# A change to a kernel

A Trainium2 kernel in raw Bass. Each change is traced through the code before it is run; then its result is given, and at the end why.

## The inputs

From the reference program:

~~~python
D_MODEL = 1024
BATCH = 1
SEQ = 256
DEPTH = 2
HEAD_DIM = 64
FOX_HEADS = 4
DIL_HEADS = 4
FOX_W = FOX_HEADS * HEAD_DIM
DIL_W = DIL_HEADS * HEAD_DIM
SSD_HEADS = 8
SSD_HEAD_DIM = 64
SSD_INNER = SSD_HEADS * SSD_HEAD_DIM
SSD_GROUPS = 2
SSD_HPG = SSD_HEADS // SSD_GROUPS
SSD_STATE = 128
SSD_CONV = 4
SSD_CHUNK = 128
SSD_CONV_CH = SSD_INNER + 2 * SSD_GROUPS * SSD_STATE
MIX_WIDTH = FOX_W + DIL_W + SSD_INNER
PROJ_SIZES = (FOX_W, FOX_W, FOX_W, FOX_HEADS, DIL_W, DIL_W, DIL_W, SSD_INNER, SSD_CONV_CH, SSD_HEADS)
IN_PROJ = sum(PROJ_SIZES)
Q_BLOCK = 128
DIL_CONFIGS = ((128, 1), (512, 4), (2048, 16))
ROPE_THETA = 500000.0
ROPE_DIM = HEAD_DIM // 4
MEM_LEN = 256
XA_HEADS = 4
XA_HEAD_DIM = D_MODEL // XA_HEADS
N_GROUPS = 4
EXPERTS_PER_GROUP = 8
N_EXPERTS = N_GROUPS * EXPERTS_PER_GROUP
TOP_K = 2
EXPERT_FF = 512
MOE_BLOCK = 128
EPS = 1e-6
kernel_name = "hybrid_fox_dilated_ssd_hmoe"
~~~

The reference program's inputs, by name, type and shape:

~~~text
x: float32 [1, 256, 1024]
mem: float32 [1, 256, 1024]
norm1_g: float32 [2, 1024]
w_in: float32 [2, 1024, 3084]
fox_fgate_b: float32 [2, 4]
fox_qn_g: float32 [2, 64]
fox_kn_g: float32 [2, 64]
dil_qn_g: float32 [2, 64]
dil_kn_g: float32 [2, 64]
ssd_conv_w: float32 [2, 4, 1024]
ssd_conv_b: float32 [2, 1024]
ssd_dt_bias: float32 [2, 8]
ssd_A_log: float32 [2, 8]
ssd_D: float32 [2, 8]
ssd_norm_g: float32 [2, 512]
w_out: float32 [2, 1024, 1024]
norm2_g: float32 [2, 1024]
mem_norm_g: float32 [2, 1024]
xa_wq: float32 [2, 1024, 1024]
xa_wkv: float32 [2, 1024, 2048]
xa_qn_g: float32 [2, 256]
xa_kn_g: float32 [2, 256]
xa_wo: float32 [2, 1024, 1024]
norm3_g: float32 [2, 1024]
router_wg: float32 [2, 1024, 4]
router_bg: float32 [2, 4]
router_we: float32 [2, 1024, 32]
router_be: float32 [2, 32]
exp_w1: float32 [2, 32, 1024, 512]
exp_w3: float32 [2, 32, 1024, 512]
exp_w2: float32 [2, 32, 512, 1024]
~~~

## The kernel

This version passes the check below. Parts that the changes do not touch are left out, as marked.

~~~python
from contextlib import ExitStack
import concourse.bass as bass
from concourse import mybir
F32 = mybir.dt.float32
I32 = mybir.dt.int32
ALU = mybir.AluOpType
ACT = mybir.ActivationFunctionType
AX = mybir.AxisListType
P = 128
DEPTH, S, D = 2, 256, 1024
NT = S // P
KC = D // P
HD, NH = 64, 4
SH, SP_, SI = 8, 64, 512
XH, XD = 4, 256
NE, FF = 32, 512
QUAD = 4
CAP = P // QUAD
NQ = NE // QUAD
NG, EPG = 4, 8
EPS = 1e-6
BIG = 1e30
C_FQK, C_FV, C_DQK, C_DV, C_Z, C_XBC, C_DT = 0, 512, 772, 1284, 1540, 2052, 3076
T_FV, T_FF, T_DQK, T_DV, T_Z, T_W = 512, 768, 780, 1292, 1548, 2060
ROWS = {}
_o = 0
for _n, _w in (("fox_qn_g", HD), ("fox_kn_g", HD), ("dil_qn_g", HD), ("dil_kn_g", HD), ("xa_qn_g", XD),
               ("xa_kn_g", XD), ("fox_fgate_b", NH), ("ssd_dt_bias", SH), ("ssd_A_log", SH), ("ssd_D", SH),
               ("router_bg", NG), ("router_be", NE)):
    ROWS[_n] = (_o, _w)
    _o += _w
ROWS_W = _o
CONST = {}
_o = 0
for _n, _w in (("ident", P), ("tri", 3 * P), ("causal", 2 * P), ("dilated", 3 * P), ("cos", NT * 8),
               ("sin", NT * 8), ("slots", CAP), ("caps", 8), ("down", NE)):
    CONST[_n] = (_o, _w)
    _o += _w
CONST_W = _o
SLOTS = 6
UNIT = 4096
DENSE = [("fv", 0), ("fqk", 0), ("xbc", 0), ("xbc", 1), ("dqk", 0), ("z0", 0), ("z1", 0), ("dv", 0),
         ("kv", 0), ("kv", 1), ("kv", 2), ("kv", 3), ("w_out", 0), ("w_out", 1), ("wq", 0), ("wq", 1),
         ("wo", 0), ("wo", 1)]
DENSE_TURNS = len(DENSE) // SLOTS
assert DENSE_TURNS * SLOTS == len(DENSE)
MOE_UNITS = 12
MOE_TURNS = MOE_UNITS // SLOTS
SPARE_UNITS = (2, 3, 4, 5)
SHIFT = len(SPARE_UNITS)
HEAD_ORDER = (0, 1, 6, 7, 2, 3, 4, 8, 9, 5, 10, 11)
def moe_slot(n, head):
    if head and n < SLOTS:
        return None if n in SPARE_UNITS else n
    return (n - SHIFT) % SLOTS
LAST_IN_SLOT = [max(n for n in range(MOE_UNITS) if moe_slot(n, False) == s) for s in range(SLOTS)]
SHORT = [MOE_TURNS - sum(moe_slot(n, True) == s for n in range(MOE_UNITS)) for s in range(SLOTS)]
IN_COLS = {"fqk": (C_FQK, 512, 0), "fv": (C_FV, 268, T_FV), "dqk": (C_DQK, 512, T_DQK), "dv": (C_DV, 256, T_DV),
           "z0": (C_Z, 256, T_Z), "z1": (C_Z + 256, 256, T_Z + 256)}
W_FV = C_DQK - C_FV
PROJ_HT = NT * T_W + NT * KC * P
IN_FIRST, IN_THEN = ("fv", "fqk"), ("dqk", "z0", "z1", "dv")
HEADS = [(fam, h) for fam in ("fox", "dil") for h in range(NH)]
BETWEEN = [[("kv", 0, 0)], [("kv", 0, 1)], [("dT", 0), ("dT", 1), ("kT", 0, 0), ("kv", 1, 0)],
           [("kT", 0, 1), ("kv", 1, 1)], [("kT", 1, 0), ("kv", 2, 0)], [("kT", 1, 1), ("kv", 2, 1)],
           [("kv", 3, 0)], [], []]
CROSS = [(t, h) for t in range(NT) for h in range(XH)]
CROSS_BETWEEN = [[("q", 1, 1)], [], [], [("qT", 1, 0), ("qT", 1, 1)], [], [("out2", 0, 0)], [("out2", 1, 0)], [], []]
L_AHEAD = 2
def list_jobs():
    def two(name, t):
        return [(name, t, 0), (name, t, 1)]
    jobs = two("hT1", 0) + two("hT1", 1)
    jobs += [("in", n, t) for n in IN_FIRST for t in range(NT)]
    jobs += [("params",)] + two("memT", 0) + two("memT", 1)
    jobs += [("cum",)] + [("xbc", i) for i in range(4)]
    jobs += two("fT", 0) + two("fT", 1)
    jobs += [("in", n, t) for n in IN_THEN for t in range(NT)]
    for k in range(len(HEADS) + 1):
        if k < len(HEADS):
            jobs += [("s", HEADS[k], t) for t in range(NT)]
        jobs += BETWEEN[k]
        if k == len(HEADS):
            jobs += [("L", h) for h in range(L_AHEAD)]
        if k:
            jobs += [("pT", HEADS[k - 1])]
            if k % 2 == 0:
                jobs += [("o", HEADS[k - 1])]
    jobs += [("xsT", t) for t in range(NT)] + [("cb", g) for g in range(2)]
    jobs += [("y", t) for t in range(NT)] + [("L", h) for h in range(L_AHEAD, SH)]
    jobs += [("kv", 3, 1)] + [("ysT", t) for t in range(NT)]
    jobs += [("out1", 0, 0), ("out1", 1, 0), ("out1", 0, 1)] + two("hT2", 0) + [("out1", 1, 1)]
    jobs += [("q", 0, 0)] + two("hT2", 1) + [("q", 1, 0), ("q", 0, 1)] + two("qT", 0)
    for j in range(len(CROSS) + 1):
        if j < len(CROSS):
            jobs += [("xs", *CROSS[j])]
        jobs += CROSS_BETWEEN[j]
        if j:
            jobs += [("xpT", *CROSS[j - 1]), ("xo", *CROSS[j - 1])]
    jobs += [("out2", 0, 1)] + two("xT", 0) + [("out2", 1, 1), ("router",)] + two("xT", 1)
    return jobs + [("rank",), ("total",)]
NB = 8
def plan_banks():
    place, uses, n, held = {}, [0] * NB, 0, set()
    for job in list_jobs():
        while n % NB in held:
            n += 1
        b = n % NB
        place[job] = (b, uses[b])
        uses[b] += 1
        if job[0] == "y":
            held.add(b)
        if job == ("L", SH - 1):
            held.clear()
        n += 1
    return place, uses
PLACE, USES = plan_banks()
LAST_USE = {"kv": lambda i: ("kv", i, 1), "xbc": lambda i: ("xbc", 2 * i + 1), "w_out": lambda i: ("out1", i, 1),
            "wq": lambda i: ("q", i, 1), "wo": lambda i: ("out2", i, 1)}
N_PARAMS = 4
V_STEPS, A_STEPS, G_STEPS = 97, 2, 19
V_MOE = 1
G_X, G_MEM, G_2 = 0, 1, 2
def last_use(unit):
    kind, i = unit
    return LAST_USE[kind](i) if kind in LAST_USE else ("in", kind, 1)
def trunk(nc, a, out):
    with ExitStack() as ctx:
        def sb(name, shape, dt=F32):
            return ctx.enter_context(nc.sbuf_tensor(name, shape, dt))
        per_layer = {}
        def sem(name, n=0):
            s = ctx.enter_context(nc.semaphore(name))
            per_layer[s] = n
            return s
        def at(s, l, n):
            return l * per_layer[s] + n
        ring = sb("ring", [P, SLOTS, UNIT])
        X = sb("X", [P, NT, D])
        H = sb("H", [P, NT, KC, P])
        proj_ht = sb("proj_ht", [P, PROJ_HT])
        conv_mem = sb("conv_mem", [P, KC * (S + 3) + NT * KC * P])
        keys_values = sb("keys_values", [P, KC * S + NT * D])
        Y = sb("Y", [P, NT, SI])
        fox_ssd = sb("fox_ssd", [P, 2 * NH * S + NT * 2 * NH * (HD + 2) + NT * SI])
        DQT = sb("DQT", [P, 4, S])
        SCO = sb("SCO", [P, 2, NT, S])
        row = sb("row", [P, ROWS_W])
        con = sb("con", [P, CONST_W])
        g_ch = sb("g_ch", [P, 3, KC])
        g3 = sb("g3", [P, DEPTH, KC])
        p_rows = sb("p_rows", [44, P])
        p_ch = sb("p_ch", [P, 44])
        wr = sb("wr", [P, KC, NG + NE])
        ss = sb("ss", [P, 6])
        ssk = sb("ssk", [P, NT, XH])
        ssf = sb("ssf", [P, NT, 16])
        smax = sb("smax", [P, 2, NT])
        ssum = sb("ssum", [P, 2, NT])
        gate_in = sb("gate_in", [P, NT, 12])
        gate_e = sb("gate_e", [P, NT, 12])
        DL = sb("DL", [P, NT, 12])
        DTs = sb("DTs", [P, NT, SH])
        CUM = sb("CUM", [P, NT, 12])
        negA = sb("negA", [P, SH])
        rt = sb("rt", [P, NT, 8])
        rg = sb("rg", [P, NT, 4, NG])
        passes = sb("passes", [P, 2])
        half = sb("half", [P, 16])
        passes_i = sb("passes_i", [P, DEPTH + 1], I32)
        over = sb("over", [P, 8])
        slot_no = sb("slot_no", [P, CAP])
        def view(buf, off, *shape):
            n = 1
            for x in shape:
                n *= x
            v = buf[:, off:off + n]
            if len(shape) == 1:
                return v
            names = "abcd"[:len(shape)]
            return v.rearrange(f"p ({' '.join(names)}) -> p {' '.join(names)}", **dict(zip(names, shape)))
        proj, HT = view(proj_ht, 0, NT * T_W), view(proj_ht, NT * T_W, NT, KC, P)
        XBCp, MT = view(conv_mem, 0, KC * (S + 3)), view(conv_mem, KC * (S + 3), NT, KC, P)
        KT = view(keys_values, 0, KC, S)
        VM = view(keys_values, KC * S, NT, D)
        FQT = view(fox_ssd, 0, 2 * NH, S)
        FQ = view(fox_ssd, 2 * NH * S, NT, 2 * NH, HD + 2)
        XS = view(fox_ssd, 2 * NH * S + NT * 2 * NH * (HD + 2), NT, SI)
        spare = (conv_mem[:, 0:UNIT], fox_ssd[:, 0:UNIT], keys_values[:, :], proj_ht[:, PROJ_HT - UNIT:])
        def ring_view(s, w):
            return view(ring[:, s, :], 0, KC, w)
        fqt_flat = FQT[:, :, :].rearrange("p a b -> p (a b)")
        pt = [proj[:, t * T_W:(t + 1) * T_W] for t in range(NT)]
        mem_raw = view(fqt_flat, 0, NT, D)
        MN = view(XBCp, 0, NT, KC, P)
        xin = view(XBCp, 0, KC, S + 3)
        xc = xin[:, :, 3:]
        mixT = H
        Q_tm = view(proj, 0, NT, D)
        QT = HT
        sq = view(SCO[:, :, :, :].rearrange("p a b c -> p (a b c)"), 0, 1024)
        fq_flat = FQ[:, :, :, :].rearrange("p a b c -> p (a b c)")
        cv = view(fq_flat, 0, 2, S)
        rope = view(fq_flat, 2 * S, 4, 2 * NH, 8)
        K_tm = XS
        dqt_flat = DQT[:, :, :].rearrange("p a b -> p (a b)")
        lg = view(dqt_flat, 0, NT, NG + NE)
        ties = view(dqt_flat, 128, NT, NE)
        em = view(dqt_flat, 192, NT, NE)
        oh = view(dqt_flat, 256, 2, NT, NE)
        gates = view(dqt_flat, 384, NT, NE)
        chosen = view(dqt_flat, 448, NT, NE)
        chosen_flat = view(dqt_flat, 448, NT * NE)
        rank = view(dqt_flat, 512, NT, NE)
        ht_flat = view(proj_ht, NT * T_W, NT * KC * P)
        sig = view(ht_flat, 0, 2, S)
        ve = view(ht_flat, 512, 512)
        Ls = view(ht_flat, 1024, 2, 3 * P)
        Ms = view(fqt_flat, 0, 2, 3 * P)
        CB = view(fqt_flat, 1024, 2, 3 * P)
        Yf = Y[:, :, :].rearrange("p t n -> p (t n)")
        PT = view(Yf, 0, 2, 2 * S)
        XG = view(proj, 0, KC, P)
        SEL = view(proj, 1024, NT, QUAD, CAP)
        SELG = view(proj, 1280, NT, QUAD, CAP)
        SELT = view(proj, 1536, S)
        assert 1792 <= PROJ_HT - UNIT
        HID = view(sq, 0, 4, P)
        HIDT = view(sq, 512, 4, P)
        SIGM = view(Yf, 0, FF)
        YS = XS[:, :, :].rearrange("p t n -> p (t n)")
        def junk(k, t):
            if k == 0:
                return (Yf, sq)[t]
            return H[:, t, :, :].rearrange("p a b -> p (a b)")
        def c_(name, *shape):
            o, w = CONST[name]
            return view(con, o, *(shape or (w,)))
        def r_(name, *shape):
            o, w = ROWS[name]
            return view(row, o, *(shape or (w,)))
        def bc(ap, *shape):
            return ap.unsqueeze(len(ap.shape)).to_broadcast([P, *shape])
        ident, tri = c_("ident"), c_("tri")
        ones = tri[:, P:2 * P]
        bank = [ctx.enter_context(nc.psum_tensor(f"bank{b}", [P, 512], F32)) for b in range(NB)]
        B_GATH, B_SELT, B_UP, B_HIDT, B_DOWN, B_SCAT = (0, 1), 2, (3, 4), 5, (6, 7), (0, 1, 3, 4)
        bank_full = [sem(f"bank_full{b}", USES[b]) for b in range(NB)]
        bank_read = [sem(f"bank_read{b}", USES[b]) for b in range(NB)]
        landed = [sem(f"landed{s}") for s in range(SLOTS)]
        spare_in = [sem(f"spare_in{i}", 16) for i in range(SHIFT)]
        x_in = [sem(f"x_in{t}") for t in range(NT)]
# ... lines 253 to 287 left out
        Y_ready = sem("Y_ready", NT)
        xmax = sem("xmax", 2 * XH)
        xprobs = sem("xprobs", 2 * XH)
        g_shift, g_exp = sem("g_shift", 1), sem("g_exp", 1)
        e_shift, e_exp = sem("e_shift", 1), sem("e_exp", 1)
# ... lines 293 to 307 left out
        def bk(job):
            return bank[PLACE[job][0]]
        def full(job, l):
            b, k = PLACE[job]
            return bank_full[b], at(bank_full[b], l, k + 1)
        def free(job, l):
            b, k = PLACE[job]
            return bank_read[b], at(bank_read[b], l, k + 1)
        def copied(job, l):
            b, k = PLACE[job]
            return bank_read[b], at(bank_read[b], l, k + 2)
        def filled(job):
            return bank_full[PLACE[job][0]]
        def read(job):
            return bank_read[PLACE[job][0]]
        def alone(eng):
            eng.sem_inc(waits_passed, 1)
        def load_passes(eng, l):
            return eng.value_load(passes_i[0:1, bass.ds(l, 1)], min_val=0, max_val=8 * DEPTH)
        def moe_quads(eng, l, quad, head=None, new_pass=None):
            before = load_passes(eng, l)
            if head:
                head(0, before * NQ)
                alone(eng)
            with eng.Fori(1 if head else 0, NQ) as q:
                quad(q, before * NQ + q)
            eng.wait_ge(passes_known, at(passes_known, l, 2))
            alone(eng)
            more = eng.snap(load_passes(eng, l + 1) - before)
            with eng.If(more > 1):
                with eng.Fori(1, more) as ps:
                    if new_pass:
                        new_pass(before + ps)
                    with eng.Fori(0, NQ) as q:
                        quad(q, (before + ps) * NQ + q)
        def landed_by(n, slot, head, l, quads):
            a_layer = DENSE_TURNS - SHORT[slot]
            layers = l * a_layer + DENSE_TURNS if head else (l + 1) * a_layer
            return layers + quads * MOE_TURNS + sum(moe_slot(m, head) == slot for m in range(n + 1))
        block = ctx.enter_context(nc.Block())
        @block.sync
        def _(sp):
            for t in range(NT):
                sp.dma_start(X[:, t, :], a["x"][0, t * P:(t + 1) * P, :]).then_inc(x_in[t], 16)
            sp.dma_start(con[:, :], a["const"]).then_inc(const_in, 16)
            def dense(kind, i, l):
                name = {"kv": "xa_wkv", "wq": "xa_wq", "w_out": "w_out", "wo": "xa_wo"}.get(kind, "w_in")
                c0, w, _ = IN_COLS.get(kind, (C_XBC if kind == "xbc" else 0, 512, 0))
                w = W_FV if kind == "fv" else w
                rows = "a (c p) n -> p (a c) n" if kind in ("w_out", "wo") else "a (p c) n -> p (a c) n"
                v = a[name][bass.ds(l, 1)].rearrange(rows, c=KC)
                return w, v[:, :, c0 + i * 512:c0 + i * 512 + w]
            with sp.Fori(0, DEPTH) as l:
                sp.wait_ge(passes_known, at(passes_known, l, 1))
                quads_before = sp.snap(load_passes(sp, l) * NQ)
                for n, (kind, i) in enumerate(DENSE):
                    if n < SLOTS:
                        sp.wait_ge(units_used, quads_before * MOE_UNITS + LAST_IN_SLOT[n] + 1)
                        alone(sp)
                    else:
                        sp.wait_ge(*full(last_use(DENSE[n - SLOTS]), l))
                        alone(sp)
                    w, src = dense(kind, i, l)
                    if kind == "fv":
                        place = ring_view(n % SLOTS, IN_COLS["fv"][1])
                        dt = a["w_in"][bass.ds(l, 1)].rearrange("a (p c) n -> p (a c) n", c=KC)[:, :, C_DT:C_DT + SH]
                        sp.dma_start(place[:, :, w:], dt).then_inc(dt_in, 16)
                    else:
                        place = ring_view(n % SLOTS, w)
                    sp.dma_start(place[:, :, 0:w], src).then_inc(landed[n % SLOTS], 16)
                def quad(q, quads, head=False):
                    for n in HEAD_ORDER if head else range(MOE_UNITS):
                        name, i = ("exp_w1", "exp_w3", "exp_w2")[n // 4], n % 4
                        w = a[name][bass.ds(l, 1)].rearrange("a e k n -> (a e) k n")[bass.ds(q * QUAD, QUAD)]
                        if name == "exp_w2":
                            src = w.rearrange("e (p c) n -> p e c n", c=4)[:, :, i, :]
                        else:
                            src = w.rearrange("e (p c) n -> p e (c n)", c=KC)[:, :, i * 1024:(i + 1) * 1024]
                        slot = moe_slot(n, head)
                        if slot is None:
                            i = SPARE_UNITS.index(n)
                            sp.wait_ge(*full((("kv", 3, 1), ("ysT", NT - 1), ("xo", 1, XH - 1), ("router",))[i], l))
                            alone(sp)
                            sp.dma_start(spare[i].rearrange("p (e n) -> p e n", e=QUAD), src).then_inc(spare_in[i], 16)
                            continue
                        if head and n < SLOTS + SHIFT:
                            sp.wait_ge(*full(last_use(DENSE[len(DENSE) - SLOTS + slot]), l))
                            alone(sp)
                        elif head:
                            sp.wait_ge(units_used, quads * MOE_UNITS + MOE_UNITS + slot + 1)
                        else:
                            sp.wait_ge(units_used, quads * MOE_UNITS + SLOTS + n + 1)
                        sp.dma_start(ring[:, slot, :].rearrange("p (e n) -> p e n", e=QUAD), src
                                     ).then_inc(landed[slot], 16)
                moe_quads(sp, l, quad, head=lambda q, quads: quad(q, quads, head=True))
            tiles_added = sp.snap(load_passes(sp, DEPTH) * (NQ * NT))
            for t in range(NT):
                sp.wait_ge(x_added, tiles_added + t + 3 - NT)
                alone(sp)
                sp.dma_start(out[0, t * P:(t + 1) * P, :], X[:, t, :]).then_inc(x_out, 16)
            sp.wait_ge(x_out, 16 * NT)
        def small_loads(eng, l):
            def load(dst, src, done):
                eng.dma_start(dst, src).then_inc(done, 16)
            load(g_ch[:, :, :], a["gains"][bass.ds(l, 1)].rearrange("a p (i c) -> (a p) i c", c=KC), params_in)
            load(p_rows[:, :], a["chan"][bass.ds(l, 1)].rearrange("a k p -> (a k) p"), params_in)
            load(row[:, :], a["rows"][bass.ds(l, 1)].to_broadcast([P, ROWS_W]), params_in)
            load(wr[:, :, :], a["router"][bass.ds(l, 1)].rearrange("a p (c n) -> (a p) c n", c=KC), params_in)
        def load_mem(eng):
            eng.dma_start(mem_raw, a["mem"][0].rearrange("(t p) d -> p t d", p=P)).then_inc(mem_in, 16)
        @block.gpsimd
        def _(pool):
            nc.gpsimd.memset(half[:, :], -0.5).then_inc(half_set, 1)
            pool.wait_ge(half_set, 1)
            with pool.Fori(0, DEPTH) as l:
                steps = [0]
                def rsqrt(ap, n, ready, k, done):
                    pool.wait_ge(ready, at(ready, l, k))
                    alone(pool)
                    nc.gpsimd.tensor_scalar(ap, ap, 1.0 / n, EPS, ALU.mult, ALU.add).then_inc(g_step, 1)
                    steps[0] += 1
                    pool.wait_ge(g_step, at(g_step, l, steps[0]))
                    nc.gpsimd.tensor_tensor(ap, ap, half[:, 0:ap.free_size()], ALU.pow).then_inc(done, 1)
                for t in range(NT):
                    rsqrt(ss[:, 2 + t:3 + t], D, x_ss, t + 1, x_rs)
                rsqrt(ss[:, 0:2], D, mem_ss, 1, mem_rs)
                for i in range(2):
                    for t in range(NT):
# ... lines 436 to 449 left out
        def _(act):
# ... lines 451 to 456 left out
            with act.Fori(0, DEPTH) as l:
                steps = [0]
                def link(ins):
                    steps[0] += 1
                    ins.then_inc(a_step, 1)
                    act.wait_ge(a_step, at(a_step, l, steps[0]))
                def copy_out(job, dst, src):
                    act.wait_ge(*full(job, l))
                    nc.scalar.copy(dst, src).then_inc(read(job), 1)
                def square_x(k, t):
                    nc.scalar.activation(junk(k, t), X[:, t, :], ACT.Square,
                                         accum_out=ss[:, 2 + t:3 + t]).then_inc(x_ss, 1)
                def norm_x(k, t):
                    act.wait_ge(x_rs, at(x_rs, l, NT * k + t + 1))
                    nc.scalar.activation(H[:, t], X[:, t, :].rearrange("p (q c) -> p c q", c=KC), ACT.Copy,
                                         scale=ss[:, 2 + t:3 + t]).then_inc(H_ready, 1)
# ... lines 473 to 490 left out
                def copy_in(n):
                    for t in range(NT):
                        _, w, dst = IN_COLS[n]
                        copy_out(("in", n, t), pt[t][:, dst:dst + w], bk(("in", n, t))[:, 0:w])
                def square_heads(n, buf):
                    for t in range(NT):
                        act.wait_ge(*copied(("in", n, t), l))
                        nc.scalar.activation(buf[:, t * 512:(t + 1) * 512], pt[t][:, IN_COLS[n][2]:IN_COLS[n][2] + 512],
                                             ACT.Square).then_inc(fd_sq, 1)
# ... lines 500 to 519 left out
                def exp_scores(k):
                    for t in range(NT):
                        act.wait_ge(scores, at(scores, l, 2 * k + t + 1))
                        w = (t + 1) * P
                        nc.scalar.activation(SCO[:, k % 2, t, 0:w], SCO[:, k % 2, t, 0:w], ACT.Exp,
                                             bias=smax[:, k % 2, t:t + 1], accum_out=ssum[:, k % 2, t:t + 1]
                                             ).then_inc(exps, 1)
                def take_kv(n, t):
                    job = ("kv", n, t)
                    if n >= 2:
                        return copy_out(job, VM[:, t, (n - 2) * 512:(n - 1) * 512], bk(job)[:, :])
                    if n == 1:
                        act.wait_ge(*full(("kT", 0, t), l))
                    copy_out(job, K_tm[:, t, :], bk(job)[:, :])
                    act.wait_ge(*copied(job, l))
# ... lines 535 to 539 left out
                for k in range(len(HEADS) + 1):
                    if k < KC:
                        if k >= 2:
                            act.wait_ge(conv_gated, at(conv_gated, l, k - 1))
                        else:
                            act.wait_ge(*full(("fT", 1, 1), l))
                            act.wait_ge(*copied(("params",), l))
                        act.wait_ge(*copied(("xbc", k // 2), l))
# ... lines 548 to 554 left out
                    for job in BETWEEN[k]:
                        if job[0] == "dT":
                            t = job[1]
                            copy_out(job, DQT[:, :, t * P:(t + 1) * P],
                                     bk(job)[:, :].rearrange("p (c s) -> p c s", c=4))
                        elif job[0] == "kv":
                            take_kv(*job[1:])
                    if k:
# ... lines 563 to 567 left out
                for h in range(SH):
                    if h == 1:
                        for t in range(NT):
                            job = ("xsT", t)
                            act.wait_ge(*full(job, l))
                            nc.scalar.mul(XS[:, t, :], bk(job)[:, :], 0.5).then_inc(read(job), 1)
                    if h in (2, 3):
# ... lines 575 to 584 left out
                def copy_q(n, t):
                    copy_out(("q", n, t), Q_tm[:, t, n * 512:(n + 1) * 512], bk(("q", n, t))[:, :])
                def square_q(t):
                    act.wait_ge(*copied(("q", 0, t), l))
                    act.wait_ge(*copied(("q", 1, t), l))
                    for h in range(XH):
                        part = slice(h * XD, (h + 1) * XD)
                        last = nc.scalar.activation(junk(1, t)[:, part], Q_tm[:, t, part], ACT.Square,
                                                    accum_out=ssk[:, t, h:h + 1])
                    last.then_inc(q_ss, 1)
# ... lines 595 to 598 left out
                for j in range(len(CROSS) + 1):
# ... lines 600 to 608 left out
                    if j:
                        t, h = CROSS[j - 1]
                        copy_out(("xpT", t, h), PT[:, (j - 1) % 2, 0:2 * P], bk(("xpT", t, h))[:, 0:2 * P])
                        copy_out(("xo", t, h), mixT[:, t, 2 * h:2 * h + 2, :],
                                 bk(("xo", t, h))[:, 0:2 * P].rearrange("p (c s) -> p c s", c=2))
                for t in range(NT):
                    act.wait_ge(X_ready, at(X_ready, l, NT + t + 1))
# ... lines 616 to 622 left out
                act.wait_ge(passes_known, at(passes_known, l, 2))
                alone(act)
                with act.If(l < DEPTH - 1):
                    small_loads(act, (l + 1).with_bounds(min_val=1, max_val=DEPTH - 1))
                def quad(q, quads):
                    act.wait_ge(selt_full, quads + 1)
                    nc.scalar.copy(SELT, bank[B_SELT][:, 0:S]).then_inc(SELT_ready, 1)
                    act.wait_ge(units_used, quads * MOE_UNITS + MOE_UNITS + 4)
                    nc.scalar.activation(SIGM, bank[B_UP[0]][:, :], ACT.Tanh, scale=0.5).then_inc(up_tanh, 1)
                    act.wait_ge(hidt_full, quads + 1)
                    nc.scalar.copy(HIDT, bank[B_HIDT][:, :].rearrange("p (c s) -> p c s", c=4)).then_inc(HIDT_ready, 1)
                    act.wait_ge(units_used, quads * MOE_UNITS + MOE_UNITS + 12)
                    for n in range(2):
                        last = nc.scalar.copy(YS[:, n * 512:(n + 1) * 512], bank[B_DOWN[n]][:, :])
                    last.then_inc(YS_ready, 1)
                def first_quad(q, quads):
                    quad(q, quads)
                    with act.If(l < DEPTH - 1):
                        load_mem(act)
                moe_quads(act, l, quad, head=first_quad)
        @block.vector
        def _(dve):
# ... lines 645 to 653 left out
            with dve.Fori(0, DEPTH) as l:
                steps = [0]
                def link(ins):
                    steps[0] += 1
                    ins.then_inc(v_step, 1)
                    dve.wait_ge(v_step, at(v_step, l, steps[0]))
                def gained(job, gain, dst):
                    dve.wait_ge(*full(job, l))
                    v.tensor_tensor(dst, bk(job)[:, :].rearrange("p (c s) -> p c s", c=4), bc(gain, 4, P), ALU.mult
                                    ).then_inc(read(job), 1)
                def copy4(job, dst):
                    dve.wait_ge(*full(job, l))
                    v.tensor_copy(dst, bk(job)[:, :].rearrange("p (c s) -> p c s", c=4)).then_inc(read(job), 1)
                def transposed_x(name, gain, t):
                    for i in range(2):
                        gained((name, t, i), gain[:, 4 * i:4 * i + 4], HT[:, t, 4 * i:4 * i + 4, :])
                def times_gain(parts, rs, gain):
                    for h, part in enumerate(parts):
                        last = v.scalar_tensor_tensor(part, part, rs[:, h:h + 1], r_(gain), ALU.mult, ALU.mult)
                    return last
# ... lines 674 to 692 left out
                v.scalar_tensor_tensor(DL[:, :, NH:], DTs[:, :, :], -1.0,
                                       negA[:, :].unsqueeze(1).to_broadcast([P, NT, SH]), ALU.mult, ALU.mult
                                       ).then_inc(DL_ready, 1)
                dve.wait_ge(*full(("params",), l))
                v.tensor_copy(p_ch[:, :], bk(("params",))[:, 0:44]).then_inc(read(("params",)), 1)
                for t in range(NT):
# ... lines 699 to 701 left out
                def sum_squares(i, buf):
                    for t in range(NT):
                        dve.wait_ge(fd_sq, at(fd_sq, l, NT * i + t + 1))
                        v.tensor_reduce(ssf[:, t, 8 * i:8 * i + 8], view(buf, 512 * t, 8, HD), AX.X, ALU.add
                                        ).then_inc(fd_ss, 1)
                sum_squares(0, Yf)
                job = ("cum",)
                dve.wait_ge(*full(job, l))
                link(v.tensor_copy(CUM[:, :, :], bk(job)[:, 0:NT * 12].rearrange("p (t n) -> p t n", t=NT)))
                v.memset(FQ[:, :, 0:NH, HD:HD + 1], 1.0)
# ... lines 712 to 738 left out
                def mask_scores(k):
                    fam = HEADS[k][0]
                    for t in range(NT):
# ... lines 742 to 744 left out
                        else:
                            mask = c_("dilated")[:, t * P:t * P + w]
                        dve.wait_ge(*full(job, l))
                        if k >= 2 and t == 0:
                            dve.wait_ge(*full(("pT", HEADS[k - 2]), l))
                        alone(dve)
                        v.tensor_tensor_reduce(out=SCO[:, k % 2, t, 0:w], in0=bk(job)[:, 0:w], in1=mask,
# ... lines 752 to 756 left out
                def normalize(p, total, done):
                    link(v.reciprocal(total, total))
                    v.tensor_scalar(p, p, total, None, ALU.mult).then_inc(done, 1)
                def conv(c):
                    dve.wait_ge(conv_tap, at(conv_tap, l, c + 1))
                    o = cv[:, c % 2, :]
                    for k in range(1, 4):
                        ins = v.scalar_tensor_tensor(o, xin[:, c, k:k + S], p_ch[:, 8 * k + c:8 * k + c + 1], o,
                                                     ALU.mult, ALU.add)
                        if k < 3:
                            link(ins)
                    ins.then_inc(conv_done, 1)
                def gate(c):
                    dve.wait_ge(conv_tanh, at(conv_tanh, l, c + 1))
                    v.scalar_tensor_tensor(xc[:, c, :], sig[:, c % 2, :], 1.0, cv[:, c % 2, :], ALU.add, ALU.mult
                                           ).then_inc(conv_gated, 1)
# ... lines 773 to 798 left out
                def exponents(h):
                    job = ("L", h)
                    if h >= 2:
                        dve.wait_ge(M_ready, at(M_ready, l, h - 1))
                    dve.wait_ge(*full(job, l))
                    v.tensor_scalar(Ls[:, h % 2, 0:S], bk(job)[:, 0:S], CUM[:, 0, NH + h:NH + h + 1], 0.0,
                                    ALU.subtract, ALU.min)
                    v.tensor_scalar(Ls[:, h % 2, S:], bk(job)[:, P:S], CUM[:, 1, NH + h:NH + h + 1], 0.0,
                                    ALU.subtract, ALU.min).then_inc(read(job), 1)
                exponents(0)
                for g in range(2):
                    job = ("cb", g)
                    dve.wait_ge(*full(job, l))
                    v.scalar_tensor_tensor(CB[:, g, :], bk(job)[:, 0:3 * P], 0.25, tri, ALU.mult, ALU.mult
                                           ).then_inc(read(job), 1)
# ... lines 814 to 825 left out
                for t in range(NT):
                    dve.wait_ge(*copied(("xsT", t), l))
                    link(v.tensor_tensor(view(Y[:, t, :], 0, SH, SP_), view(XS[:, t, :], 0, SH, SP_),
                                         bc(r_("ssd_D"), SH, SP_), ALU.mult))
                    dve.wait_ge(*full(("y", t), l))
                    v.tensor_tensor(Y[:, t, :], Y[:, t, :], bk(("y", t))[:, :], ALU.add).then_inc(read(("y", t)), 1)
                    dve.wait_ge(z_tanh, at(z_tanh, l, t + 1))
# ... lines 833 to 837 left out
                for t in range(NT):
                    dve.wait_ge(y_rs, at(y_rs, l, t + 1))
                    v.tensor_scalar(Y[:, t, :], Y[:, t, :], ss[:, 4 + t:5 + t], None, ALU.mult).then_inc(Y_ready, 1)
                for t in range(NT):
                    gained(("ysT", t), p_ch[:, 40:44], mixT[:, t, 4:8, :])
                def residual(name, n, t):
                    job = (name, n, t)
                    dve.wait_ge(*full(job, l))
                    x = X[:, t, n * 512:(n + 1) * 512]
                    v.tensor_tensor(x, x, bk(job)[:, :], ALU.add).then_inc(read(job), 1)
                    if n == 1:
                        dve.wait_ge(*copied((name, 0, t), l))
                        dve.wait_ge(*copied((name, 1, t), l))
                        dve.sem_inc(X_ready, 1)
# ... lines 852 to 857 left out
                def norm_q(t):
                    dve.wait_ge(q_rs, at(q_rs, l, t + 1))
                    times_gain([Q_tm[:, t, h * XD:(h + 1) * XD] for h in range(XH)], ssk[:, t, :], "xa_qn_g"
                               ).then_inc(q_normed, 1)
                def transposed_q(t):
                    for i in range(2):
                        copy4(("qT", t, i), QT[:, t, 4 * i:4 * i + 4, :])
                norm_q(0)
                transposed_q(0)
                for j in range(len(CROSS) + 1):
                    if j < len(CROSS):
                        job = ("xs", *CROSS[j])
                        dve.wait_ge(*full(job, l))
                        if j >= 2:
                            dve.wait_ge(*full(("xpT", *CROSS[j - 2]), l))
                        m = smax[:, j % 2, 0:1]
                        link(v.tensor_reduce(m, bk(job)[:, 0:S], AX.X, ALU.max))
                        v.tensor_scalar(m, m, -XD ** -0.5, None, ALU.mult).then_inc(xmax, 1)
                    if j == 2:
                        norm_q(1)
# ... lines 878 to 890 left out
                job = ("router",)
                dve.wait_ge(*full(job, l))
                dve.wait_ge(x_rs, at(x_rs, l, 3 * NT))
                bias, w = view(row, ROWS["router_bg"][0], NG + NE), NG + NE
# ... lines 895 to 899 left out
                def select(q):
                    mine = rank[:, :, bass.ds(q * QUAD, QUAD)].unsqueeze(3).to_broadcast([P, NT, QUAD, CAP])
                    places = slot_no[:, :].unsqueeze(1).unsqueeze(1).to_broadcast([P, NT, QUAD, CAP])
                    return v.tensor_tensor(SEL, mine, places, ALU.is_equal)
                def first_max(src, n, top, hot):
                    tmp = ties[:, :, 0:n]
                    link(v.tensor_reduce(top, src, AX.X, ALU.max))
                    for t in range(NT):
                        last = v.scalar_tensor_tensor(tmp[:, t], src[:, t], top[:, t], c_("down")[:, 0:n],
                                                      ALU.is_equal, ALU.mult)
                    link(last)
                    link(v.tensor_reduce(rt[:, :, 7:8], tmp, AX.X, ALU.max))
                    link(v.tensor_tensor(hot, tmp, rt[:, :, 7:8].to_broadcast([P, NT, n]), ALU.is_equal))
# ... lines 913 to 926 left out
                job = ("rank",)
                dve.wait_ge(*full(job, l))
                link(v.tensor_tensor(rank[:, :, :], chosen[:, :, :],
                                     bk(job)[:, 0:NT * NE].rearrange("p (t n) -> p t n", t=NT), ALU.mult))
# ... lines 931 to 935 left out
                def gates_and_passes():
# ... lines 937 to 946 left out
                    job = ("total",)
                    dve.wait_ge(*full(job, l))
                    link(v.tensor_reduce(passes[:, 1:2], bk(job)[:, 0:NE], AX.X, ALU.max))
                    link(v.tensor_tensor(over[:, :], passes[:, 1:2].to_broadcast([P, 8]), c_("caps"), ALU.is_gt))
# ... lines 951 to 954 left out
                    assert steps[0] == V_STEPS, ("V", steps)
                def quad(q, quads, first=False):
                    n_steps = [0]
                    def step(ins):
                        n_steps[0] += 1
                        ins.then_inc(v_moe, 1)
                        dve.wait_ge(v_moe, quads * V_MOE + n_steps[0])
# ... lines 962 to 988 left out
                def new_pass(passes_before):
                    v.tensor_scalar(slot_no[:, :], slot_no[:, :], float(CAP), None, ALU.add).then_inc(places_set, 1)
                    dve.wait_ge(places_set, passes_before + 1)
                    alone(dve)
# ... lines 993 to 995 left out
        def _(pe):
            def mm(dst, lhsT, rhs, start=True, stop=True):
                return nc.tensor.matmul(dst, lhsT, rhs, start=start, stop=stop)
            pe.wait_ge(const_in, 16)
            with pe.Fori(0, DEPTH) as l:
# ... lines 1001 to 1003 left out
                pe.wait_ge(vector_layer, at(vector_layer, l, 1))
                def transposes(job, srcs, last_wait=lambda eng: None):
                    pe.wait_ge(*free(job, l))
                    last_wait(pe)
                    for i, src in enumerate(srcs):
                        last = nc.tensor.transpose(bk(job)[0:src.shape[1], i * P:i * P + src.shape[0]], src,
                                                   ident[0:src.shape[0], 0:src.shape[0]])
                    last.then_inc(filled(job), 1)
                def arrived(unit):
                    n = DENSE.index(unit)
                    pe.wait_ge(landed[n % SLOTS], (turn[SHORT[n % SLOTS]] + n // SLOTS + 1) * 16)
                    if unit[0] == "fv":
                        pe.wait_ge(dt_in, at(dt_in, l, 16))
                    return ring_view(n % SLOTS, IN_COLS.get(unit[0], (0, 512))[1])
                def tile_job(job, unit, t, lhs):
                    w = arrived(unit)
                    pe.wait_ge(*free(job, l))
                    for c in range(KC):
                        last = mm(bk(job)[:, 0:w.shape[2]], lhs[:, t, c, :], w[:, c, :], start=c == 0, stop=c == KC - 1)
                    last.then_inc(filled(job), 1)
                def both_copied(name, t):
                    for i in range(2):
                        pe.wait_ge(*copied((name, t, i), l))
                def transpose_h(k, name, t):
                    pe.wait_ge(H_ready, at(H_ready, l, NT * k + (NT if k == 0 else t + 1)))
                    for i in range(2):
                        transposes((name, t, i), [H[:, t, 4 * i + j, :] for j in range(4)])
# ... lines 1031 to 1036 left out
                pe.wait_ge(params_in, at(params_in, l, 16 * N_PARAMS))
                transposes(("params",), [p_rows[:, :]], last_wait=alone)
                pe.wait_ge(MN_ready, at(MN_ready, l, 1))
                for t in range(NT):
# ... lines 1041 to 1046 left out
                mm(bk(job)[:, 12:24], ones, DL[:, 0, :], stop=False)
                mm(bk(job)[:, 12:24], tri[:, 0:P], DL[:, 1, :], start=False).then_inc(filled(job), 1)
                for i in range(4):
                    job = ("xbc", i)
# ... lines 1051 to 1068 left out
                def score(k):
                    fam, h = HEADS[k]
                    for t in range(NT):
                        job, w = ("s", HEADS[k], t), (t + 1) * P
                        pe.wait_ge(*free(job, l))
                        if fam == "fox":
                            q, kk = FQT[0:HD + 2, h, t * P:(t + 1) * P], FQT[0:HD + 2, NH + h, 0:w]
                        else:
                            r = slice(HD * (h % 2), HD * (h % 2) + HD)
                            q, kk = DQT[r, h // 2, t * P:(t + 1) * P], DQT[r, 2 + h // 2, 0:w]
                        mm(bk(job)[:, 0:w], q, kk).then_inc(filled(job), 1)
                def spread(h):
                    job = ("L", h)
                    pe.wait_ge(*free(job, l))
                    d = [DL[:, t, NH + h:NH + h + 1].to_broadcast([P, P]) for t in range(NT)]
                    mm(bk(job)[:, 0:S], d[0], tri[:, 0:S], stop=False)
                    mm(bk(job)[:, P:S], d[1], tri[:, 0:P], start=False).then_inc(filled(job), 1)
                for k in range(len(HEADS) + 1):
                    if k == NH:
# ... lines 1088 to 1091 left out
                    for job in BETWEEN[k]:
                        if job[0] == "kv":
                            tile_job(job, ("kv", job[1]), job[2], MT)
                        elif job[0] == "kT":
                            n, t = job[1:]
                            pe.wait_ge(k_normed, at(k_normed, l, NT * n + t + 1))
                            transposes(job, [K_tm[:, t, j * P:(j + 1) * P] for j in range(4)])
                        else:
                            t = job[1]
                            pe.wait_ge(DQ_ready, at(DQ_ready, l, t + 1))
# ... lines 1102 to 1110 left out
                    if k % 2 == 0:
                        job = ("o", HEADS[k - 1])
                        pe.wait_ge(*free(job, l))
                        for k2 in (k - 2, k - 1):
                            fam, h = HEADS[k2]
                            pe.wait_ge(*copied(("pT", HEADS[k2]), l))
                            r = slice(HD * (k2 % 2), HD * (k2 % 2) + HD)
                            v0 = (T_FV if fam == "fox" else T_DV) + HD * h
                            mm(bk(job)[r, 0:S], pt[0][:, v0:v0 + HD], PT[:, k2 % 2, 0:S], stop=False)
                            last = mm(bk(job)[r, P:S], pt[1][:, v0:v0 + HD], PT[:, k2 % 2, S:3 * P], start=False)
                        last.then_inc(filled(job), 1)
                pe.wait_ge(conv_gated, at(conv_gated, l, KC))
# ... lines 1123 to 1132 left out
                for h in range(SH):
# ... lines 1134 to 1137 left out
                    M = Ms[:, h % 2, :]
                    y0 = mm(bk(("y", 0))[:, c], M[:, 0:P], XS[:, 0, c])
                    if h == SH - 1:
                        y0.then_inc(filled(("y", 0)), 1)
                    mm(bk(("y", 1))[:, c], M[:, P:S], XS[:, 0, c], stop=False)
                    y1 = mm(bk(("y", 1))[:, c], M[:, S:], XS[:, 1, c], start=False)
                    y1.then_inc(filled(("y", 1)) if h == SH - 1 else y_head, 1)
                tile_job(("kv", 3, 1), ("kv", 3), 1, MT)
                for t in range(NT):
                    pe.wait_ge(Y_ready, at(Y_ready, l, t + 1))
                    transposes(("ysT", t), [Y[:, t, j * P:(j + 1) * P] for j in range(4)])
                for k in (1, 3, 5, 7):
                    pe.wait_ge(*copied(("o", HEADS[k]), l))
                pe.wait_ge(*copied(("ysT", 0), l))
                for n in range(2):
                    tile_job(("out1", n, 0), ("w_out", n), 0, mixT)
                pe.wait_ge(*copied(("ysT", 1), l))
                tile_job(("out1", 0, 1), ("w_out", 0), 1, mixT)
                transpose_h(1, "hT2", 0)
                tile_job(("out1", 1, 1), ("w_out", 1), 1, mixT)
                def transpose_q(t):
                    pe.wait_ge(q_normed, at(q_normed, l, t + 1))
                    for i in range(2):
                        transposes(("qT", t, i), [Q_tm[:, t, (4 * i + j) * P:(4 * i + j + 1) * P] for j in range(4)])
# ... lines 1162 to 1170 left out
                for j in range(len(CROSS) + 1):
# ... lines 1172 to 1185 left out
                    if j == 5:
                        for h in range(XH):
                            pe.wait_ge(*copied(("xo", 0, h), l))
                    if j in (5, 6):
                        tile_job(("out2", j - 5, 0), ("wo", j - 5), 0, mixT)
# ... lines 1191 to 1195 left out
                    transposes(("xpT", t, h), [SCO[:, b, 0, m * P:(m + 1) * P] for m in range(2)])
                    job = ("xo", t, h)
                    pe.wait_ge(*copied(("xpT", t, h), l))
                    pe.wait_ge(*free(job, l))
# ... lines 1200 to 1204 left out
                    last.then_inc(filled(job), 1)
                for h in range(XH):
                    pe.wait_ge(*copied(("xo", 1, h), l))
                def transpose_x(t):
                    pe.wait_ge(X_ready, at(X_ready, l, NT + t + 1))
                    dealt = X[:, t, :].rearrange("p (q c) -> p c q", c=KC)
                    for i in range(2):
                        transposes(("xT", t, i), [dealt[:, 4 * i + j, :] for j in range(4)])
                def logits(t):
                    both_copied("xT", t)
                    w = NG + NE
                    for c in range(KC):
                        last = mm(bk(("router",))[:, t * w:(t + 1) * w], HT[:, t, c, :], wr[:, c, :],
                                  start=c == 0, stop=c == KC - 1)
                    return last
                tile_job(("out2", 0, 1), ("wo", 0), 1, mixT)
                transpose_x(0)
                tile_job(("out2", 1, 1), ("wo", 1), 1, mixT)
                pe.wait_ge(*free(("router",), l))
                logits(0)
                transpose_x(1)
                logits(1).then_inc(filled(("router",)), 1)
                job = ("rank",)
                pe.wait_ge(chosen_ready, at(chosen_ready, l, 1))
                pe.wait_ge(*free(job, l))
                mm(bk(job)[:, 0:NT * NE], tri[:, 0:P], chosen_flat, stop=False)
                mm(bk(job)[:, NE:NT * NE], ones, chosen[:, 0, :], start=False).then_inc(filled(job), 1)
                job = ("total",)
                pe.wait_ge(*free(job, l))
# ... lines 1234 to 1236 left out
                pe.wait_ge(H_ready, at(H_ready, l, 3 * NT))
                alone(pe)
                def quad(q, quads, head=False):
                    def landed_unit(n):
                        slot = moe_slot(n, head)
                        if slot is None:
                            i = SPARE_UNITS.index(n)
                            pe.wait_ge(spare_in[i], at(spare_in[i], l, 16))
                            return spare[i].rearrange("p (e c n) -> p e c n", e=QUAD, n=512)
                        pe.wait_ge(landed[slot], landed_by(n, slot, head, l, quads) * 16)
                        return ring[:, slot, :].rearrange("p (e c n) -> p e c n", e=QUAD, n=512)
                    pe.wait_ge(sel_ready, quads + 1)
                    sel = SEL.rearrange("p t e s -> p t (e s)")
                    selg = SELG.rearrange("p t e s -> p t (e s)")
                    def gather(piece):
                        for c in range(2):
                            col = (piece // 2 * 2 + c) * P
                            for t in range(NT):
                                last = mm(bank[B_GATH[piece % 2]][:, col:col + P], H[:, t, 2 * piece + c, :],
                                          sel[:, t, :], start=t == 0, stop=t == NT - 1)
                        last.then_inc(gath_full, 1)
# ... lines 1258 to 1292 left out
                    for i in range(4):
                        t, n = i // 2, i % 2
                        mm(bank[B_SCAT[i]][:, :], SELT[:, t * P:(t + 1) * P], YS[:, n * 512:(n + 1) * 512]
                           ).then_inc(scat_full, 1)
                moe_quads(pe, l, quad, head=lambda q, quads: quad(q, quads, head=True))
def constants():
    import numpy as np
    p = np.arange(P)[:, None]
    j = np.arange(P)[None, :]
    con = np.zeros((P, CONST_W), np.float32)
    def put(name, v):
        o, w = CONST[name]
        con[:, o:o + w] = v
    put("ident", p == j)
    tri = (p <= j).astype(np.float32)
    put("tri", np.concatenate([tri, np.ones((P, P)), tri], 1))
    put("causal", np.concatenate([np.zeros((P, P)), np.where(j <= p, 0.0, -BIG)], 1))
    dil = []
    for t in range(NT):
        d = (t * P + p) - np.arange((t + 1) * P)[None, :]
        m = sum(((d >= 0) & (d <= w) & (d % r == 0)).astype(np.float64) for w, r in ((128, 1), (512, 4), (2048, 16)))
        dil.append(np.where(m > 0, HD ** 0.5 * np.log(np.maximum(m, 1)), -BIG))
    put("dilated", np.concatenate(dil, 1))
    inv = np.power(np.float32(500000.0), -2.0 * np.arange(8, dtype=np.float32) / np.float32(16)).astype(np.float32)
    ang = np.arange(S, dtype=np.float32)[:, None] * inv[None, :]
    for name, f in (("cos", np.cos), ("sin", np.sin)):
        put(name, f(ang).astype(np.float32).reshape(NT, P, 8).transpose(1, 0, 2).reshape(P, NT * 8))
    put("slots", np.arange(CAP)[None, :])
    put("caps", (np.arange(8) * CAP)[None, :])
    put("down", (NE - np.arange(NE))[None, :])
    return con
WEIGHTS = ["x", "mem", "w_in", "w_out", "xa_wq", "xa_wkv", "xa_wo", "exp_w1", "exp_w3", "exp_w2"]
def lay_out(inputs):
    import numpy as np
    g = {n: np.asarray(v) for n, v in inputs.items()}
    arrays = {n: np.ascontiguousarray(g[n]) for n in WEIGHTS}
    arrays["rows"] = np.concatenate([g[n] for n in ROWS], axis=1)
    arrays["chan"] = np.concatenate([g["ssd_conv_w"].reshape(DEPTH, -1, P), g["ssd_conv_b"].reshape(DEPTH, -1, P),
                                     g["ssd_norm_g"].reshape(DEPTH, -1, P)], axis=1)
    gains = np.stack([g["norm1_g"], g["mem_norm_g"], g["norm2_g"]], axis=1).reshape(DEPTH, 3, P, KC)
    arrays["gains"] = np.ascontiguousarray(gains.transpose(0, 2, 1, 3)).reshape(DEPTH, P, 3 * KC)
    arrays["gain3"] = np.ascontiguousarray(g["norm3_g"].reshape(DEPTH, P, KC).transpose(1, 0, 2)).reshape(P, -1)
    arrays["router"] = np.concatenate([g["router_wg"], g["router_we"]], axis=2).reshape(DEPTH, P, -1)
    arrays["const"] = constants()
    return arrays
def kernel(**inputs):
    import concourse.bacc as bacc
    from concourse.bass_utils import run_bass_kernel_spmd
    nc = bacc.Bacc("TRN2", target_bir_lowering=False, num_devices=1)
    arrays = lay_out(inputs)
    aps = {n: nc.dram_tensor(n, v.shape, mybir.dt.from_np(v.dtype), kind="ExternalInput").ap()
           for n, v in arrays.items()}
    out = nc.dram_tensor("out", (1, S, D), F32, kind="ExternalOutput").ap()
    trunk(nc, aps, out)
    r = run_bass_kernel_spmd(nc, [arrays], core_ids=[0])
    return r.results[0]["out"]
~~~

## The check

Each version is built for the chip and then run in the instruction-level simulator with its race detector on. The run must end, and the outputs must be finite and agree with the reference within bounds. A version can fail by a data race, a semaphore race, a deadlock, NaN or inf, wrong values, a read of memory that it has not written, or a refusal by the build. The simulator fills memory that was never written with NaN and refuses most reads of bytes that still belong to an earlier tile. The race detector takes semaphore waits and drains, with what follows from them, as order. Queue order serves between TensorE's matmuls and transposes, except in the row-tile case below; on another engine it does not order a compute instruction's write after an earlier compute instruction's read, whatever the distance. It also counts as data races, when nothing orders them, two engines on one PSUM bank and 32-partition quadrant, reads included; two matmuls from different row tiles of one tiling mode into one bank and quadrant; and two Pool instructions in which different Q7 cores both read or both write the same 16 partitions, the cores being counted from each operand's start partition. A wait on an engine's compute instruction covers its earlier compute instructions. Most reads of SBUF or PSUM bytes last written under another tensor's name are refused, padding included.

## Change 1, to the kernel above

~~~diff
--- before.py
+++ after.py
@@ -46,12 +46,14 @@
 assert DENSE_TURNS * SLOTS == len(DENSE)
 MOE_UNITS = 12
 MOE_TURNS = MOE_UNITS // SLOTS
-SPARE_UNITS = (2, 3, 4, 5)
+SPARE_UNITS = (2, 3, 4, 5, 6)
 SHIFT = len(SPARE_UNITS)
-HEAD_ORDER = (0, 1, 6, 7, 2, 3, 4, 8, 9, 5, 10, 11)
+HEAD_ORDER = (2, 0, 1, 7, 8, 3, 4, 5, 9, 10, 6, 11)
 def moe_slot(n, head):
-    if head and n < SLOTS:
-        return None if n in SPARE_UNITS else n
+    if head and n in SPARE_UNITS:
+        return None
+    if head and n < SPARE_UNITS[0]:
+        return n
     return (n - SHIFT) % SLOTS
 LAST_IN_SLOT = [max(n for n in range(MOE_UNITS) if moe_slot(n, False) == s) for s in range(SLOTS)]
 SHORT = [MOE_TURNS - sum(moe_slot(n, True) == s for n in range(MOE_UNITS)) for s in range(SLOTS)]
@@ -136,6 +138,7 @@
         def at(s, l, n):
             return l * per_layer[s] + n
         ring = sb("ring", [P, SLOTS, UNIT])
+        ahead = sb("ahead", [P, UNIT])
         X = sb("X", [P, NT, D])
         H = sb("H", [P, NT, KC, P])
         proj_ht = sb("proj_ht", [P, PROJ_HT])
@@ -186,7 +189,7 @@
         FQT = view(fox_ssd, 0, 2 * NH, S)
         FQ = view(fox_ssd, 2 * NH * S, NT, 2 * NH, HD + 2)
         XS = view(fox_ssd, 2 * NH * S + NT * 2 * NH * (HD + 2), NT, SI)
-        spare = (conv_mem[:, 0:UNIT], fox_ssd[:, 0:UNIT], keys_values[:, :], proj_ht[:, PROJ_HT - UNIT:])
+        spare = (ahead[:, :], conv_mem[:, 0:UNIT], fox_ssd[:, 0:UNIT], keys_values[:, :], proj_ht[:, PROJ_HT - UNIT:])
         def ring_view(s, w):
             return view(ring[:, s, :], 0, KC, w)
         fqt_flat = FQT[:, :, :].rearrange("p a b -> p (a b)")
@@ -386,8 +389,9 @@
                         slot = moe_slot(n, head)
                         if slot is None:
                             i = SPARE_UNITS.index(n)
-                            sp.wait_ge(*full((("kv", 3, 1), ("ysT", NT - 1), ("xo", 1, XH - 1), ("router",))[i], l))
-                            alone(sp)
+                            if i:
+                                sp.wait_ge(*full((("kv", 3, 1), ("ysT", NT - 1), ("xo", 1, XH - 1), ("router",))[i - 1], l))
+                                alone(sp)
                             sp.dma_start(spare[i].rearrange("p (e n) -> p e n", e=QUAD), src).then_inc(spare_in[i], 16)
                             continue
                         if head and n < SLOTS + SHIFT:
@@ -1338,7 +1342,7 @@
 def kernel(**inputs):
     import concourse.bacc as bacc
     from concourse.bass_utils import run_bass_kernel_spmd
-    nc = bacc.Bacc("TRN2", target_bir_lowering=False, num_devices=1)
+    nc = bacc.Bacc("TRN2", target_bir_lowering=False, num_devices=1, dynamic_dma_scratch_size=256)
     arrays = lay_out(inputs)
     aps = {n: nc.dram_tensor(n, v.shape, mybir.dt.from_np(v.dtype), kind="ExternalInput").ap()
            for n, v in arrays.items()}
~~~

### Trace

1. The hunks in order.
   - Constants: `SPARE_UNITS` gains unit 6, so `SHIFT` is 5. `HEAD_ORDER` is reordered and `moe_slot` rewritten. Through them `LAST_IN_SLOT`, `SHORT`, the `landed[...]` counts, the SP waits and the length of `spare_in` change.
   - Buffer: `ahead`, [128, 4096] F32, is added.
   - `spare`: `ahead` is put in front, so units 2 to 6 map to ahead, conv_mem, fox_ssd, keys_values and the proj_ht tail.
   - SP: spare index 0 gets no wait; the others use the old list at `i - 1`.
   - Build: `dynamic_dma_scratch_size=256` is passed.

2. Slots by hand. For a normal quad, (n-5)%6 gives units 0..11 the slots 1,2,3,4,5,0,1,2,3,4,5,0. In the head, unit 0 has slot 0, unit 1 slot 1, units 2 to 6 are spare, and 7,8,9,10,11 have slots 2,3,4,5,0. `LAST_IN_SLOT` is [11,6,7,8,9,10]. Head uses per slot are 2,1,1,1,1,1, so `SHORT` is [0,1,1,1,1,1]. The values are still only 0 and 1, which `turn[SHORT[...]]` already met (it was [0,0,1,1,1,1]). `HEAD_ORDER` names each of 0..11 once.

3. Do the `landed` counts agree? Slot 1: three dense loads plus head unit 1 make 4. `landed_by(1, 1, True, 0, 0)` is 0*2 + 3 + 0 + 1 = 4. In quad 1, unit 0 expects (0+1)*2 + 1*2 + 1 = 5, the fifth load; unit 6 expects 6. After 8 quads of layer 0 the count is 4 + 14 = 18, and layer 1's formula gives 1*2 + 8*2 = 18. Slot 0: 3 dense, head unit 0 gives 4, unit 11 gives 5; quad 1's unit 5 expects 3 + 2 + 1 = 6. All agree. Within each slot the issue order equals unit order (0 before 11).

4. SP waits for head units in the ring. The test `n < SLOTS + SHIFT` is now n < 11. Units 0, 1, 7, 8, 9, 10 wait for the last use of `DENSE[12 + slot]`: w_out 0, w_out 1, wq 0, wq 1, wo 0, wo 1. Each is the last dense tenant of its slot. Unit 11 takes the `elif`: units_used >= quads*12 + 12 + 0 + 1, which is unit 0 used, the previous tenant of slot 0. Right tenants in each case.

5. Normal-quad waits: units_used >= quads*12 + 6 + n + 1 means "unit n-6 used". In quad 1, unit 0 goes to slot 1, whose last head tenant is unit 1, while the wait asks for head unit 6. That is later than needed but covers unit 1, since an increment by a later TensorE matmul covers earlier ones. Unit 5 waits for head unit 11, the real tenant of slot 0.

6. Can SP and TensorE block each other? SP's head sequence is: 2 none, 0 out1(0,1), 1 out1(1,1), 7 q(0,1), 8 q(1,1), 3 kv(3,1), 4 ysT(1), 5 xo(1,3), 9 out2(0,1), 10 out2(1,1), 6 router, 11 unit 0 used. The full waits are all for work before the MoE phase, whose dense weights were issued earlier. Unit 11 needs only unit 0 used, and unit 0 has been issued. Quad 1's unit 0 waits for head unit 6, also issued. No cycle appears.

7. `ahead` has no wait of its own. Could layer 1's DMA overwrite bytes that layer 0's matmuls still read? TensorE reads unit 2 only through `landed_unit(2)` in the head quad. Before layer 1's dense load into slot 0, SP waits for units_used >= quads_before*12 + 11 + 1, the final unit of the final quad of layer 0. That passes only after TensorE has finished head unit 2, and SP issues the `ahead` DMA after it. Layer 0's first write has no earlier access to these bytes.

8. Read side: `spare_in` has `SHIFT` = 5 semaphores with 16 per layer, and TensorE waits for at(spare_in[i], l, 16). Layer 1's increments follow SP's units_used wait, hence follow layer 0's wait. Only one DMA per semaphore is in flight, as the Trainium skill's DMA page recommends for completion counts. The read uses the same tensor `ahead`, fully written: 4 experts x 1024 = 4096 columns.

9. The moved tenants. Unit 3 takes conv_mem after kv(3,1), unit 4 fox_ssd[0:4096] after ysT(1), unit 5 keys_values after xo(1,3), unit 6 the proj_ht tail after router. Each buffer keeps its former gate. Is anything rewritten before the later unit number is used? YS is XS, at fox_ssd 3104..4127, overlapping unit 4. ACT writes it after units_used reaches the twelfth unit. `load_mem` writes fox_ssd 0..2047, also after that wait on ACT. The proj_ht tail starts at 6168 - 4096 = 2072, while XG, SEL, SELG and SELT end at 1792. HID, HIDT and SIGM lie in SCO and Y. Parts of `quad` are left out, but the printed views do not touch the tails.

10. Operands: `ahead` is SBUF F32, read by TensorE as matmul operands like the other spares, and DMA-written on SP over 128 partitions. Legal.

11. Space in bytes per partition. ring 98304, ahead 16384, X 8192, H 8192, proj_ht 24672, conv_mem 16480, keys_values 16384, Y 4096, fox_ssd 16512, DQT 4096, SCO 4096: 217408. row 832*4 = 3328 and con 1256*4 = 5024: 225760. g_ch 96, g3 64, p_rows 512, p_ch 176, wr 1152: 227760. ss 24, ssk 32, ssf 128, smax 16, ssum 16: 227976. gate_in, gate_e, DL, CUM 96 each and DTs 64: 228424. negA 32, rt 64, rg 128, passes 8, half 64, passes_i 12, over 32, slot_no 128: 228892.

12. The limit is 224 KiB = 229376, less 256 scratch = 229120, so 228 bytes remain. If each tensor is rounded to 32 bytes, p_ch, ss, smax, ssum, passes and passes_i add 16+8+16+16+24+20 = 100: total 228992, 128 left. Before the change the same rounding gives 212608 against 212992, 384 left. The net cost is 16384 - 16128 = 256 bytes. Hidden builder allocations up to 128 bytes still fit; coarser rounding might not. The Trainium skill's SBUF page gives 224 KiB active and a 16 KiB scratch for software descriptor rings, and says nothing of rounding.

13. Does anything need that scratch? The skill's DMA page ties the SBUF descriptor rings to DMAs issued from GpSimd, not SP or ACT. The printed DMAs are on SP and ACT (`small_loads(act, ...)`, `load_mem(act)`). The printed Pool lines show only memset and arithmetic. Some Pool lines and ACT's opening are left out and cannot be judged.

14. Weighing. Counts, tenants, gates and order all close. The riskiest new access is the ungated DMA into `ahead` in layer 1, closed by `sp.wait_ge(units_used, quads_before * MOE_UNITS + LAST_IN_SLOT[n] + 1)`. The remaining danger is a refusal for space with at most 128 to 228 bytes of slack; the printed sum fits. The forecast is a pass.

Verdict before the run: it passes the check (chance of passing: 84 in 100).

### Result

The version was refused by the build.

~~~text
AssertionError: ran out of SBUF while allocating tensor slot_no (dt.float32[128, 32]); need 128B, have 96B (base=229248, top=229344)
  line 1350, in kernel: trunk(nc, aps, out)
  line 175, in trunk: slot_no = sb("slot_no", [P, CAP])
  line 132, in sb: return ctx.enter_context(nc.sbuf_tensor(name, shape, dt))
~~~

## Trying a fix

The message says that `slot_no` needs 128 bytes and only 96 lie between its base 229248 and the top 229344, so 32 bytes are missing. Step 12 left 128 bytes after its 32-byte rounding. The rounded tensors before `slot_no` sum to 228864; with the 256 of scratch that is 229120, and the reported base is 128 higher. The top is 32 below 229376. These 160 bytes, likely the builder's own, exceed the 128 left. `ahead = sb("ahead", [P, UNIT])` set it off: it takes 16384 while the smaller scratch returns 16128. A repair must free 32 bytes while keeping `ahead`. `smax` and `ssum` hold 16 bytes each and, by that rounding, occupy 32 each. One tensor holding both fills 32 exactly, with no byte shared and no lifetime changed. Shrinking the scratch further would rest on an unprinted minimum.

~~~diff
--- before.py
+++ after.py
@@ -159,6 +159,6 @@
         ssk = sb("ssk", [P, NT, XH])
         ssf = sb("ssf", [P, NT, 16])
-        smax = sb("smax", [P, 2, NT])
-        ssum = sb("ssum", [P, 2, NT])
+        smax_ssum = sb("smax_ssum", [P, 4, NT])
+        smax, ssum = smax_ssum[:, 0:2, :], smax_ssum[:, 2:4, :]
         gate_in = sb("gate_in", [P, NT, 12])
         gate_e = sb("gate_e", [P, NT, 12])
~~~

With 32 bytes saved, `slot_no` starts at 229216 and its 128 bytes end at 229344, exactly the reported top. The printed uses only slice `smax` and `ssum`, which works on a view as it does for `xin`; the two halves stay disjoint, so no new hazard arises. The risks are a later allocation in left-out lines with no slack remaining, a hidden use that needs a tensor handle, and a run-time fault in the change that the refusal hid. The traced counts and gates make a pass likely. Chance of passing: 86 in 100.

The patched version passed the check.

The pass confirms that freeing 32 bytes was enough and that the two halves serve as views in the left-out lines too; the patched version was not run on a chip. The patch cures the fault: `ahead`, the unit order and the gates stay, no wait is added and no overlap is given up. By the cause's arithmetic `slot_no` now ends at the top, so any further tensor needs space from elsewhere.

## Why change 1 failed

The deciding rule is that tensors, scratch and the builder's own bytes must all fit in the 224 KiB of a partition. The 224 KiB is from the Trainium skill's SBUF page, and the base and top are from the message; the 32-byte rounding is likely, since it leaves a round 128 over, and the patch bears it out for `smax` and `ssum`: joining two tensors of 16 bytes can free the missing 32 only if each was padded. Before the change there was no `ahead`: with the page's 16 KiB of scratch, the tensors ended 224 bytes below the reported top.

On a chip. The build refuses this version, so no program exists and nothing reaches a chip.

The trace in hindsight. Step 12 went wrong. Its sums were right, but it took 229376 less the scratch as the limit, which left 128 bytes for the builder's own, and these came to 160. Step 14 turned this into "the printed sum fits".

The printed code showed how tight the change is: it costs 256 bytes net, and step 12 itself said that coarser rounding might not fit. The builder's bytes stand in no printed line, but a margin of 128 out of 229376 was not evidence of a fit. It called for a forecast of refusal or close to even odds, not 84.

Steps 2 to 10 recount correctly, and the patched version, which keeps all that logic, bears them out in the simulator. Step 13 found no printed GpSimd DMA that would need the scratch; the patched version's pass in the simulator with the scratch still at 256 agrees, though it does not show what the left-out Pool lines would need on a chip.

To carry over. When a new SBUF tensor leaves little room, even one paid for by shrinking the DMA scratch, add every tensor in bytes rounded to 32 and leave room for the builder's own bytes, which were 160 per partition here. A remainder smaller than that is a refusal.
